# A change to a kernel

A Trainium2 kernel in Tile for eight cores. Each change is traced through the code before it is run; then its result is given, and at the end why.

## The inputs

From the reference program:

~~~python
D_MODEL = 1024
BATCH = 1
SEQ = 1024
DEPTH = 2
N_MIXERS = 2
N_LRU_LAYERS = (DEPTH + 1) // 2
N_SB_LAYERS = DEPTH // 2
LRU_HEADS = max(4, D_MODEL // 64)
LRU_BLOCK = max(16, (((4 * D_MODEL) // 3) // LRU_HEADS) // 16 * 16)
LRU_WIDTH = LRU_HEADS * LRU_BLOCK
LRU_C = 8.0
CONV_WIDTH = 4
SB_HEAD_DIM = 64
SB_HEADS = max(4, D_MODEL // SB_HEAD_DIM)
SB_WIDTH = SB_HEADS * SB_HEAD_DIM
Q_BLOCK = 128
RMS_EPS = 1e-6
kernel_name = "hybrid_rglru_stickbreaking_trunk"
_drawn_inputs = setup_float32
def setup_float32(seed: int = 0) -> dict:
    key = jax.random.key(0)
    ks = jax.random.split(key, 12)
    f32 = jnp.float32
    x = jax.random.normal(ks[0], (BATCH, SEQ, D_MODEL), f32)
    norm_g = 1.0 + 0.02 * jax.random.normal(ks[1], (DEPTH, D_MODEL), f32)
    final_norm_g = 1.0 + 0.02 * jax.random.normal(ks[2], (D_MODEL,), f32)
    lru_w_in = jax.random.normal(ks[3], (N_LRU_LAYERS, D_MODEL, 2 * LRU_WIDTH), f32) * D_MODEL ** -0.5
    lru_conv_w = jax.random.normal(ks[4], (N_LRU_LAYERS, CONV_WIDTH, LRU_WIDTH), f32) * CONV_WIDTH ** -0.5
    lru_conv_b = 0.01 * jax.random.normal(ks[5], (N_LRU_LAYERS, LRU_WIDTH), f32)
    lru_w_gates = jax.random.normal(ks[6], (N_LRU_LAYERS, LRU_HEADS, LRU_BLOCK, 2 * LRU_BLOCK), f32) * LRU_BLOCK ** -0.5
    lru_b_gates = 0.01 * jax.random.normal(ks[7], (N_LRU_LAYERS, LRU_HEADS, 2 * LRU_BLOCK), f32)
    u = jax.random.uniform(ks[8], (N_LRU_LAYERS, LRU_WIDTH), f32, minval=0.9, maxval=0.999)
    a0 = u ** (1.0 / LRU_C)
    lru_lambda = jnp.log(a0) - jnp.log1p(-a0)
    lru_w_out = jax.random.normal(ks[9], (N_LRU_LAYERS, LRU_WIDTH, D_MODEL), f32) * LRU_WIDTH ** -0.5
    sb_w_in = jax.random.normal(ks[10], (N_SB_LAYERS, D_MODEL, 4 * SB_WIDTH), f32) * D_MODEL ** -0.5
    sb_w_out = jax.random.normal(ks[11], (N_SB_LAYERS, SB_WIDTH, D_MODEL), f32) * SB_WIDTH ** -0.5
    return {"x": x, "norm_g": norm_g, "final_norm_g": final_norm_g,
            "lru_w_in": lru_w_in, "lru_conv_w": lru_conv_w, "lru_conv_b": lru_conv_b,
            "lru_w_gates": lru_w_gates, "lru_b_gates": lru_b_gates, "lru_lambda": lru_lambda,
            "lru_w_out": lru_w_out, "sb_w_in": sb_w_in, "sb_w_out": sb_w_out}
def setup_float32(seed=0):
    import zlib
    import numpy as np
    out = dict(_drawn_inputs(seed))
    spreads = {}
    factors = {'norm_g': 3.594, 'final_norm_g': 2.784, 'lru_b_gates': 8.0}
    for name, (base, spread) in spreads.items():
        noise = np.random.default_rng([zlib.crc32(name.encode()), seed]).standard_normal(out[name].shape)
        drawn = base * np.exp(spread * noise) if base else spread * noise
        out[name] = __import__('jax').numpy.asarray(drawn.astype(out[name].dtype))
    for name, factor in factors.items():
        out[name] = (out[name] * factor).astype(out[name].dtype)
    return out
def setup_inputs():
    return {k: jnp.asarray(v).astype(jnp.bfloat16) for k, v in setup_float32(0).items()}
~~~

## The kernel

This version passes the check below.

~~~python
from concourse import mybir
import concourse.bass as bass
from concourse.libnrt import (
    TRN2_NUM_CORES_PER_NODE,
    PhysicalAddress,
    get_dma_mask_from_physical,
    logical_to_physical_core_id,
)
BF = mybir.dt.bfloat16
F32 = mybir.dt.float32
AF = mybir.ActivationFunctionType
OP = mybir.AluOpType
GROUPS = [list(range(8))]
ALL = ("core_a", "core_b", "hbm")
EPS = 1e-6
BIG = 30000.0
def input_shard_spec():
    return {
        "lru_conv_w": (None, None, ALL),
        "lru_conv_b": (None, ALL),
        "lru_w_gates": (None, ALL, None, None),
        "lru_b_gates": (None, ALL, None),
        "lru_lambda": (None, ALL),
    }
def kernel(tc, ins, outs):
    nc = tc.nc
    V, S, G, T, SY = nc.vector, nc.scalar, nc.gpsimd, nc.tensor, nc.sync
    out = outs[0][0]
    x = ins["x"][0]
    from contextlib import ExitStack
    es = ExitStack()
    with es:
        wp = es.enter_context(tc.sbuf_pool(name="wp", bufs=1))
        wo1 = wp.tile([128, 10, 1024], BF, name="wo1")
        wo2 = wp.tile([128, 8, 1024], BF, name="wo2")
        sbw = wp.tile([128, 8, 512], BF, name="sbw")
        sbr = sbw
        h2T = [[wp.tile([128, 8, 2, 128], BF, name=f"h2T{f}{i}") for i in range(2)] for f in range(2)]
        rB = [wp.tile([128, 8, 65], F32, name=f"rB{f}") for f in range(2)]
        rbo = [wp.tile([128, 65], F32, name=f"rbo{f}") for f in range(2)]
        vr = [wp.tile([128, 4], F32, name=f"vr{f}") for f in range(2)]
        x2b = [[wp.tile([128, 256], BF, name=f"x2b{f}{i}") for i in range(2)] for f in range(2)]
        h2o = [[wp.tile([128, 2, 128], BF, name=f"h2o{f}{i}") for i in range(2)] for f in range(2)]
        xown = wp.tile([128, 2, 512], BF, name="xown")
        x2 = [wp.tile([128, 512], F32, name=f"x2{f}") for f in range(2)]
        fg = wp.tile([128, 512], BF, name="fg")
        sel2 = wp.tile([128, 128], F32, name="sel2")
        yg = [wp.tile([80, 8, 2, 64], BF, name=f"yg{f}") for f in range(2)]
        og = [wp.tile([128, 8, 64], BF, name=f"og{c}") for c in range(2)]
        ob = [wp.tile([128, 512], BF, name=f"ob{c}") for c in range(2)]
        sq2 = wp.tile([128, 512], BF, name="sq2")
        ident = wp.tile([128, 128], BF, name="ident")
        identf = wp.tile([128, 128], F32, name="identf")
        negtri = wp.tile([128, 128], BF, name="negtri")
        selw = wp.tile([128, 255], BF, name="selw")
        ygr = [wp.tile([128, 5, 2, 64], BF, name=f"ygr{f}") for f in range(2)]
        ogr = [wp.tile([128, 8, 64], BF, name=f"ogr{c}") for c in range(2)]
        kA = wp.tile([128, 2, 1024], BF, name="kA")
        qA = wp.tile([128, 2, 1024], BF, name="qA")
        mhalf = wp.tile([128, 8], F32, name="mhalf")
        stat2 = wp.tile([128, 8], F32, name="stat2")
        prm = wp.tile([128, 28], F32, name="prm")
        prmb = wp.tile([128, 28], BF, name="prmb")
        lru = ExitStack()
        lp = lru.enter_context(tc.sbuf_pool(name="lp", bufs=1))
        psm = lru.enter_context(tc.psum_pool(name="psm", bufs=5))
        pst = lru.enter_context(tc.psum_pool(name="pst", bufs=3))
        xs = [lp.tile([128, 1024], BF, name=f"x{i}") for i in range(8)]
        xT = [lp.tile([128, 8, 512], BF, name=f"xT{i}") for i in range(2)]
        wir = [lp.tile([128, 8, 160], BF, name=f"wir{i}") for i in range(2)]
        wx = lp.tile([128, 8, 2, 128], BF, name="wx")
        wc = lp.tile([128, 8, 128], BF, name="wc")
        rstdB = [lp.tile([128, 512], F32, name=f"rstdB{i}") for i in range(2)]
        xbs = [lp.tile([80, 1040], BF, name=f"xbs{i}") for i in range(2)]
        xc = [lp.tile([96, 1024], BF, name=f"xc{i}") for i in range(2)]
        wg = lp.tile([96, 2, 160], BF, name="wg")
        praw = [lp.tile([n, 128], BF, name=f"praw{i}") for i, n in enumerate((8, 2, 10, 8))]
        L = lp.tile([80, 2], F32, name="L")
        m4L = lp.tile([80, 2], F32, name="m4L")
        p2L = lp.tile([80, 2], F32, name="p2L")
        diag = lp.tile([80, 8, 80], BF, name="diag")
        ssq = [lp.tile([128, 4], F32, name=f"ssq{i}") for i in range(2)]
        rs = [lp.tile([128, 4], F32, name=f"rs{i}") for i in range(2)]
        thg = [lp.tile([80, 512], BF, name=f"thg{h}") for h in range(2)]
        junk = lp.tile([128, 512], BF, name="junk")
        sqj = lp.tile([128, 1024], BF, name="sqj")
        def quad(name, dt):
            return [[lp.tile([80, 512], dt, name=f"{name}{h}{f}") for f in range(2)] for h in range(2)]
        thr, thi, av = quad("thr", F32), quad("thi", BF), quad("av", F32)
        Wv = thr
        sg, p1, qq = quad("sg", BF), quad("p1", BF), quad("qq", BF)
        gs = [[lp.tile([96, 512], BF, name=f"gs{h}{f}") for f in range(2)] for h in range(2)]
        hh, sW = quad("hh", BF), quad("sW", BF)
        def warm(n):
            pw = psm.tile([128, 512], F32, name="pw", tag="m")
            for _ in range(n):
                T.matmul(pw[:], lhsT=junk[:, 0:128], rhs=junk[:], start=True, stop=True)
        ms = ExitStack()
        ms.enter_context(tc.manual_schedule())
        V.memset(ident[:], 1.0)
        V.memset(praw[1][:], 0.0)
        V.memset(praw[2][:], 0.0)
        V.memset(junk[:], 0.0)
        S.dma_start(out=praw[1][0:2, 0:80], in_=ins["lru_lambda"][0].rearrange("(h p) -> h p", p=80))
        S.activation(L[:], junk[0:80, 0:2], AF.Softplus)
        for i in range(4):
            SY.dma_start(out=xs[i][:], in_=x[128 * i:128 * i + 128, :])
        SY.dma_start(out=praw[0][:], in_=ins["norm_g"][0].rearrange("(k p) -> k p", p=128))
        SY.dma_start(out=praw[2][0:8, 0:80], in_=ins["lru_conv_w"][0].rearrange("k (h p) -> (k h) p", p=80))
        SY.dma_start(out=praw[2][8:10, 0:80], in_=ins["lru_conv_b"][0].rearrange("(h p) -> h p", p=80))
        pid = G.partition_id()
        G.affine_select(out=ident[:], in_=ident[:], pattern=[[1, 128]], base=0, channel_multiplier=-1,
                        compare_op=OP.is_equal, fill=0.0)
        def load_wi(p):
            G.dma_start(out=wir[p][:, :, 0:160], in_=ins["lru_w_in"][0][:, bass.ds(pid * 160 + 1280 * p, 160)].rearrange("(k p) c -> p k c", p=128))
        load_wi(0)
        load_wi(1)
        G.memset(mhalf[:], -0.5)
        G.memset(xc[0][64:96], 1.0)
        G.memset(xc[1][64:96], 1.0)
        V.memset(wx[:, :, :, 80:96], 0.0)
        def selects():
            G.memset(negtri[:], -1.0)
            G.affine_select(out=negtri[:], in_=negtri[:], pattern=[[-1, 128]], base=0, channel_multiplier=1,
                            compare_op=OP.is_gt, fill=0.0)
            for h in range(2):
                rows = slice(64 - 64 * h, 96 - 64 * h)
                G.memset(kA[rows, h], -1.0)
                G.affine_select(out=kA[rows, h].rearrange("p (j s) -> p j s", s=128),
                                in_=kA[rows, h].rearrange("p (j s) -> p j s", s=128),
                                pattern=[[-1, 8], [0, 128]], base=0, channel_multiplier=1,
                                compare_op=OP.is_gt, fill=0.0)
        def load_sbw(w):
            G.dma_start(out=sbr[:, :, 128 * w:128 * w + 128],
                        in_=ins["sb_w_in"][0][:, bass.ds(pid * 128 + 1024 * w, 128)].rearrange("(k p) c -> p k c", p=128))
        V.tensor_copy(identf[:], ident[:])
        V.tensor_copy(sel2[:], ident[:])
        V.tensor_copy(sel2[0:64, 64:128], ident[0:64, 0:64])
        V.tensor_copy(sel2[64:128, 0:64], ident[64:128, 64:128])
        V.memset(xbs[0][:, 0:3], 0.0)
        V.memset(xbs[1][:, 0:3], 0.0)
        warm(5)
        def rsqrt(dst, src, n):
            V.tensor_scalar(out=src, in0=src, scalar1=1.0 / 1024.0, scalar2=EPS, op0=OP.mult, op1=OP.add)
            G.tensor_tensor(out=dst, in0=src, in1=mhalf[:, 0:n], op=OP.pow)
        def SQ(i):
            S.activation(sqj[:], xs[i][:], AF.Square, accum_out=ssq[i // 4][:, i % 4:i % 4 + 1])
        def TR(i):
            pt = pst.tile([128, 8, 128], BF, name="pt")
            for k in range(8):
                T.transpose(pt[:, k], xs[i][:, 128 * k:128 * k + 128], ident[:])
            V.tensor_copy(xT[i // 4][:, :, 128 * (i % 4):128 * (i % 4) + 128], pt[:])
        def BC(hf):
            pb = psm.tile([128, 512], F32, name="pb", tag="m")
            for i in range(4):
                T.matmul(pb[:, 128 * i:128 * i + 128], lhsT=rs[hf][:, i:i + 1].to_broadcast([128, 128]),
                         rhs=identf[:], start=True, stop=True)
            V.tensor_copy(rstdB[hf][:], pb[:])
        lhs = {(0, 0): lambda k: wx[:, k, 0, 0:80], (0, 1): lambda k: wx[:, k, 0, 0:112], (1, 0): lambda k: wx[:, k, 1],
               (1, 1): lambda k: wx[:, k, 1, 0:112], (2, 0): lambda k: wc[:, k], (2, 1): lambda k: wc[:, k]}
        rows = {(0, 0): 80, (0, 1): 112, (1, 0): 128, (1, 1): 112, (2, 0): 128, (2, 1): 128}
        def inproj(w, hf, bc=None, ps=None, ks=range(8)):
            if ps is None:
                ps = psm.tile([128, 512], F32, name="ps", tag="m")
            for k in ks:
                T.matmul(ps[0:rows[w, hf]], lhsT=lhs[w, hf](k), rhs=xT[hf][:, k], start=(k == 0), stop=(k == 7))
                if bc is not None and k == 5:
                    BC(bc)
            return ps
        def XBE(ps, h, f):
            V.tensor_tensor(out=xbs[h][:, 3 + 512 * f:3 + 512 * f + 512], in0=ps[0:80], in1=rstdB[f][0:80], op=OP.mult)
        def GX(ps, f, h):
            V.tensor_tensor(out=gs[h][f][64:80], in0=ps[96:112], in1=rstdB[f][96:112], op=OP.mult)
        pcs = {}
        def CONV(h, f, bias=True):
            pc = psm.tile([80, 512], F32, name="pc", tag="m")
            for k in range(4):
                T.matmul(pc[:], lhsT=diag[:, 2 * k + h], rhs=xbs[h][:, 512 * f + k:512 * f + k + 512], start=(k == 0), stop=(k == 3))
            pcs[h, f] = pc
            if bias:
                BIAS(h, f)
        def BIAS(h, f):
            pc = pcs[h, f]
            V.tensor_scalar(out=xc[h][0:80, 512 * f:512 * f + 512], in0=pc[:], scalar1=prm[0:80, 18 + h:19 + h], scalar2=None, op0=OP.add)
        def GATES(h, f):
            t = slice(512 * f, 512 * f + 512)
            pr = psm.tile([80, 512], F32, name="pr", tag="m")
            T.matmul(pr[:], lhsT=wg[0:81, h, 0:80], rhs=xc[h][0:81, t], start=True, stop=True)
            pi = psm.tile([80, 512], F32, name="pi", tag="m")
            T.matmul(pi[:], lhsT=wg[0:81, h, 80:160], rhs=xc[h][0:81, t], start=True, stop=True)
            S.activation(thr[h][f][:], pr[:], AF.Tanh, scale=0.5)
            S.activation(thi[h][f][:], pi[:], AF.Tanh, scale=0.5)
            S.activation(av[h][f][:], thr[h][f][:], AF.Exp, scale=m4L[:, h:h + 1], bias=m4L[:, h:h + 1])
            S.activation(Wv[h][f][:], thr[h][f][:], AF.Tanh, scale=p2L[:, h:h + 1], bias=p2L[:, h:h + 1])
        def P1(h, f):
            t = slice(512 * f, 512 * f + 512)
            G.tensor_scalar(out=thi[h][f][:], in0=thi[h][f][:], scalar1=1.0, scalar2=1.0, op0=OP.mult, op1=OP.add)
            G.tensor_tensor(out=p1[h][f][:], in0=thi[h][f][:], in1=xc[h][0:80, t], op=OP.mult)
        def SQRT(h, f):
            S.activation(sW[h][f][:], Wv[h][f][:], AF.Sqrt, scale=0.25)
        def QQ(h, f):
            V.scalar_tensor_tensor(out=qq[h][f][:], in0=av[h][f][:], scalar=1.0, in1=p1[h][f][:], op0=OP.add, op1=OP.mult)
        def SCAN(h, f):
            V.tensor_tensor(out=qq[h][f][:], in0=sW[h][f][:], in1=qq[h][f][:], op=OP.mult)
            V.tensor_tensor_scan(out=hh[h][f][:], data0=av[h][f][:], data1=qq[h][f][:],
                                 initial=(0.0 if f == 0 else hh[h][0][:, 511:512]), op0=OP.mult, op1=OP.add)
        def GE(pg, h, f):
            r = slice(64 * h, 64 * h + 64)
            V.tensor_tensor(out=gs[h][f][0:64], in0=pg[r], in1=rstdB[f][r], op=OP.mult)
        def TG(h, f):
            if f == 0:
                S.activation(thg[h][:], gs[h][f][0:80], AF.Tanh, scale=0.5)
                G.tensor_scalar(out=thg[h][:], in0=thg[h][:], scalar1=0.5, scalar2=0.5, op0=OP.mult, op1=OP.add)
                G.tensor_tensor(out=sg[h][f][:], in0=thg[h][:], in1=gs[h][f][0:80], op=OP.mult)
            else:
                S.activation(sg[h][f][:], gs[h][f][0:80], AF.Silu)
        def YG(h, f):
            V.tensor_tensor(out=yg[f][:, :, h], in0=hh[h][f][:].rearrange("p (s t) -> p s t", t=64),
                            in1=sg[h][f][:].rearrange("p (s t) -> p s t", t=64), op=OP.mult)
        def foldsb(k):
            V.tensor_scalar(out=sbw[:, k], in0=sbr[:, k], scalar1=prm[:, 20 + k:21 + k], scalar2=None, op0=OP.mult)
        def fold(ks):
            for k in ks:
                V.tensor_scalar(out=wx[:, k, :, 0:80], in0=wir[0][:, k].rearrange("p (h c) -> p h c", h=2), scalar1=prm[:, k:k + 1],
                                scalar2=None, op0=OP.mult)
        def foldg():
            w4 = wir[1][:].rearrange("p k (h c) -> p k h c", h=2)
            for h in range(2):
                V.tensor_tensor(out=wx[:, :, 1 - h, 96:112], in0=w4[:, :, h, 64:80],
                                in1=prmb[:, 0:8].unsqueeze(2).to_broadcast([128, 8, 16]), op=OP.mult)
            V.tensor_copy(wx[:, :, 1, 112:128], wx[:, :, 0, 96:112])
        def foldc():
            w4 = wir[1][:].rearrange("p k (h c) -> p k h c", h=2)
            for k in range(8):
                G.tensor_scalar(out=wc[:, k].rearrange("p (h c) -> p h c", h=2), in0=w4[:, k, :, 0:64], scalar1=prm[:, k:k + 1],
                                scalar2=1.0, op0=OP.mult, op1=OP.mult)
        def small(i, n, lo):
            pp = psm.tile([128, n], BF, name="pp", tag="m")
            T.transpose(pp[:], praw[i][:], ident[0:n, 0:n])
            V.tensor_copy(prm[:, lo:lo + n], pp[:])
            V.tensor_copy(prmb[:, lo:lo + n], pp[:])
        for i in range(4):
            SQ(i)
            if i == 0:
                for m in range(4, 8):
                    SY.dma_start(out=xs[m][:], in_=x[128 * m:128 * m + 128, :])
                SY.dma_start(out=praw[3][:], in_=ins["norm_g"][1].rearrange("(k p) -> k p", p=128))
                SY.dma_start(out=wg[0:80], in_=ins["lru_w_gates"][0].rearrange("h i o -> i h o"))
                SY.dma_start(out=wg[80:81], in_=ins["lru_b_gates"][0].unsqueeze(0))
                for R in range(8):
                    SY.dma_start(out=wo1[16 * R:16 * R + 16],
                                 in_=ins["lru_w_out"][0][R * 160:R * 160 + 160].rearrange("(b a) d -> a b d", a=16))
            TR(i)
            if i == 0:
                small(1, 2, 8)
                S.activation(L[:], prm[0:80, 8:10], AF.Softplus, scale=-1.0)
        small(0, 8, 0)
        warm(1)
        fold(range(5))
        rsqrt(rs[0][:], ssq[0][:], 4)
        fold(range(5, 8))
        for i in range(4, 8):
            SQ(i)
        xh = x.rearrange("(f s) c -> s f c", f=2)
        for n in range(2):
            G.dma_start(out=xown[64 * n:64 * n + 64], in_=xh[bass.ds(pid * 64, 64), :, 512 * n:512 * n + 512])
        for n in range(2):
            SY.dma_start(out=fg[64 * n:64 * n + 64], in_=ins["final_norm_g"][512 * n:512 * n + 512].unsqueeze(0).to_broadcast([64, 512]))
        V.tensor_scalar(out=m4L[:], in0=L[:], scalar1=-4.0, scalar2=None, op0=OP.mult)
        V.tensor_scalar(out=p2L[:], in0=L[:], scalar1=2.0, scalar2=None, op0=OP.mult)
        x00 = inproj(0, 0)
        foldc()
        small(2, 10, 10)
        foldg()
        V.tensor_tensor(out=diag[:], in0=ident[0:80, 0:80].unsqueeze(1).to_broadcast([80, 8, 80]),
                        in1=prmb[0:80, 10:18].unsqueeze(2).to_broadcast([80, 8, 80]), op=OP.mult)
        BC(0)
        XBE(x00, 0, 0)
        x10 = inproj(1, 0)
        CONV(0, 0, False)
        XBE(x10, 1, 0)
        BIAS(0, 0)
        CONV(1, 0)
        load_sbw(0)
        load_sbw(1)
        rsqrt(rs[1][:], ssq[1][:], 4)
        GATES(0, 0)
        P1(0, 0)
        load_sbw(3)
        V.tensor_tensor(out=gs[0][0][64:96], in0=x10[96:128], in1=rstdB[0][96:128], op=OP.mult)
        TR(4)
        GATES(1, 0)
        P1(1, 0)
        gd = psm.tile([128, 512], F32, name="gd", tag="m")
        T.matmul(gd[0:16], lhsT=ident[64:96, 80:96], rhs=gs[0][0][64:96], start=True, stop=True)
        g0 = inproj(2, 0)
        V.tensor_copy(gs[1][0][64:80], gd[0:16])
        TR(5)
        BC(1)
        GE(g0, 0, 0)
        GE(g0, 1, 0)
        TR(6)
        TG(0, 0)
        TG(1, 0)
        TR(7)
        small(3, 8, 20)
        load_sbw(2)
        QQ(0, 0)
        SQRT(0, 0)
        SQRT(1, 0)
        x01 = inproj(0, 1)
        QQ(1, 0)
        SCAN(0, 0)
        YG(0, 0)
        SCAN(1, 0)
        YG(1, 0)
        XBE(x01, 0, 1)
        x11 = inproj(1, 1)
        GX(x01, 1, 1)
        XBE(x11, 1, 1)
        CONV(0, 1)
        GX(x11, 1, 0)
        g1 = inproj(2, 1)
        GATES(0, 1)
        with tc.collective(replica_groups=GROUPS, sems=8,
                           shared_outs=[t[:] for t in (*ygr, *h2T[0], *h2T[1], *rB)]) as cc:
            sA, sH, sR = cc.sems[0:2], cc.sems[2:6], cc.sems[6:8]
            def a2a1(f):
                n = cc.remote_dma_broadcast_einops(ygr[f][:], yg[f][:], remote_sem=sA[f],
                                                   rearrange="R (b a) S h t -> S (R a) b h t", sizes={"a": 16})
                cc.wait_inc(sA[f], n, acquire=[ygr[f][:]])
            def omm(f, i, po):
                for j in range(10):
                    for n in range(2):
                        T.matmul(po[64 * n:64 * n + 64], lhsT=ygr[f][:, j % 5, j // 5],
                                 rhs=wo1[:, j, 512 * n + 256 * i:512 * n + 256 * i + 256], start=(j == 0), stop=(j == 9))
                V.tensor_tensor(out=x2b[f][i][:], in0=po[:], in1=xown[:, f, 256 * i:256 * i + 256], op=OP.add)
            na = {}
            def otr(f, i, pt, eng=S):
                for k in range(2):
                    T.transpose(pt[:, k], x2b[f][i][:, 128 * k:128 * k + 128], ident[:])
                (S.copy if eng is S else V.tensor_copy)(h2o[f][i][:], pt[:])
                na[f, i] = cc.remote_dma_broadcast_einops(h2T[f][i][:], h2o[f][i][:], remote_sem=sH[2 * f + i],
                                                          repeat="R p k t -> S p R k t")
            def ostat(f, po):
                for i in range(2):
                    t = slice(256 * i, 256 * i + 256)
                    V.tensor_tensor(out=x2[f][:, t], in0=po[i][:], in1=xown[:, f, t], op=OP.add)
            def osq(f):
                S.activation(sq2[:], x2[f][:], AF.Square, accum_out=stat2[:, f:f + 1])
            def orstd(f, p1_):
                T.matmul(p1_, lhsT=sel2[:], rhs=stat2[:, f:f + 1], start=True, stop=True)
                V.tensor_scalar(out=stat2[:, f:f + 1], in0=p1_, scalar1=1.0 / 1024.0, scalar2=EPS, op0=OP.mult, op1=OP.add)
                G.tensor_tensor(out=rbo[f][:, 64:65], in0=stat2[:, f:f + 1], in1=mhalf[:, 0:1], op=OP.pow)
            def orB(f, p2_):
                T.matmul(p2_, lhsT=rbo[f][0:64, 64:65].to_broadcast([64, 128]), rhs=identf[0:64, 0:64], start=True, stop=True)
                V.tensor_copy(rbo[f][:, 0:64], p2_)
                n = cc.remote_dma_broadcast_einops(rB[f][:], rbo[f][:], remote_sem=sR[f], repeat="R p t -> S p R t")
                cc.wait_inc(sR[f], n, acquire=[rB[f][:]])
            def hwait(f, i):
                cc.wait_inc(sH[2 * f + i], na[f, i], acquire=[h2T[f][i][:]])
            a2a1(0)
            selects()
            P1(0, 1)
            for k in (0, 1, 4, 5):
                foldsb(k)
            po0 = [psm.tile([128, 256], F32, name="po", tag="m") for _ in range(2)]
            omm(0, 0, po0[0])
            omm(0, 1, po0[1])
            otr(0, 0, pst.tile([128, 2, 128], BF, name="pt2", tag="pt"), V)
            otr(0, 1, pst.tile([128, 2, 128], BF, name="pt2", tag="pt"), V)
            ostat(0, po0)
            osq(0)
            CONV(1, 1)
            pb = psm.tile([128, 512], F32, name="pb0", tag="m")
            orstd(0, pb[:, 0:1])
            GATES(1, 1)
            pb = psm.tile([128, 512], F32, name="pb0", tag="m")
            orB(0, pb[:, 0:64])
            GE(g1, 0, 1)
            GE(g1, 1, 1)
            for k in (2, 3, 6, 7):
                foldsb(k)
            P1(1, 1)
            QQ(0, 1)
            SQRT(0, 1)
            SQRT(1, 1)
            QQ(1, 1)
            TG(0, 1)
            TG(1, 1)
            SCAN(0, 1)
            SCAN(1, 1)
            YG(0, 1)
            YG(1, 1)
            a2a1(1)
            lru.close()
            ap = es.enter_context(tc.sbuf_pool(name="ap", bufs=1))
            ar = es.enter_context(tc.sbuf_pool(name="ar", bufs=6))
            ph = ExitStack()
            pa = es.enter_context(tc.psum_pool(name="pa", bufs=2))
            pz = es.enter_context(tc.psum_pool(name="pz", bufs=2))
            pm = ph.enter_context(tc.psum_pool(name="pm", bufs=2))
            qP = ap.tile([128, 1024], BF, name="qP")
            kP = ap.tile([128, 1024], BF, name="kP")
            vT = ap.tile([128, 8, 128], BF, name="vT")
            sgt = ap.tile([128, 1024], BF, name="sgt")
            gt = ap.tile([128, 1024], BF, name="gt")
            tg = ap.tile([128, 1024], BF, name="tg")
            x3 = [ap.tile([128, 512], F32, name=f"x3{c}") for c in range(2)]
            sr = ap.tile([128, 4], F32, name="sr")
            epst = ap.tile([128, 1], F32, name="epst")
            oall = wo1[:].rearrange("p j d -> p (j d)")[:, 0:7168].rearrange("p (c r d) -> p c r d", c=2, r=7)
            V.memset(epst[:], EPS)
            def proj(w, c, i, ps):
                for k in range(2):
                    for n in range(2):
                        T.matmul(ps[:], lhsT=sbw[:, 4 * n + 2 * i + k, 128 * w:128 * w + 128], rhs=h2T[c][i][:, :, k, 64 * n:64 * n + 64],
                                 start=(i == 0 and k == 0 and n == 0), stop=(i == 1 and k == 1 and n == 1))
                return ps
            def rBc(c):
                return rB[c][:, :, 0:64]
            def c4(ap_):
                return ap_.rearrange("p (r t) -> p r t", t=64)
            def evq(ps, c):
                V.scalar_tensor_tensor(out=c4(qP[:, 512 * c:512 * c + 512]), in0=c4(ps[:]), scalar=0.125, in1=rBc(c), op0=OP.mult, op1=OP.mult)
            def evk(ps, c):
                V.tensor_tensor(out=c4(kP[:, 512 * c:512 * c + 512]), in0=c4(ps[:]), in1=rBc(c), op=OP.mult)
            def evg(ps, c):
                V.tensor_tensor(out=c4(gt[:, 512 * c:512 * c + 512]), in0=c4(ps[:]), in1=rBc(c), op=OP.mult)
            def pad(c):
                for h in range(2):
                    r = slice(64 * h, 64 * h + 64)
                    t = slice(512 * c, 512 * c + 512)
                    V.tensor_copy(qA[r, h, t], qP[r, t])
                    V.tensor_copy(kA[r, h, t], kP[r, t])
            blist = [(c, j) for c in range(2) for j in range(4 * c + 4)]
            blocks = {}
            def geom(c, j):
                lo = max(128 * j, 512 * c)
                return lo, 512 * (c + 1) - lo
            def phase1(c, j):
                lo, w = geom(c, j)
                z = pz.tile([128, 2, 512], F32, name="z", tag="z")
                for h in range(2):
                    r = slice(64 * h, 64 * h + 64)
                    T.matmul(z[:, h, 0:w], lhsT=kP[r, 128 * j:128 * j + 128], rhs=qP[r, lo:lo + w], start=True, stop=True)
                spf = ap.tile([128, 2, w], F32, name=f"spf{c}_{j}")
                sp = ap.tile([128, 2, w], BF, name=f"sp{c}_{j}")
                S.activation(spf[:], z[:, :, 0:w], AF.Softplus)
                if 128 * j >= 512 * c:
                    G.affine_select(out=sp[:, :, 0:128], in_=spf[:, :, 0:128], pattern=[[0, 2], [1, 128]], base=0,
                                    channel_multiplier=-1, compare_op=OP.is_gt, fill=0.0)
                    G.affine_select(out=spf[:, :, 0:128], in_=spf[:, :, 0:128], pattern=[[0, 2], [1, 128]], base=0,
                                    channel_multiplier=-1, compare_op=OP.is_gt, fill=BIG)
                else:
                    G.tensor_copy(sp[:], spf[:])
                blocks[c, j] = (spf, sp)
            def sp1(c, j):
                lo, w = geom(c, j)
                spf, sp = blocks[c, j]
                if 128 * j >= 512 * c and w > 128:
                    V.tensor_copy(sp[:, :, 128:w], spf[:, :, 128:w])
            pR = {}
            def rsum(c):
                pR = pa.tile([128, 512], F32, name="pR", tag="av")
                m = 2 * c + 2
                for j in range(m):
                    for g in range(2):
                        for h in range(2):
                            o = 64 - 64 * h + 32 * g
                            i = j + m * g
                            lo, w = geom(c, i)
                            T.matmul(pR[o:o + 32, 512 - w:512], lhsT=selw[:, 127 - i:159 - i], rhs=blocks[c, i][1][:, h],
                                     start=(j == 0), stop=(j == m - 1))
                for h in range(2):
                    o = 64 - 64 * h
                    if c == 0:
                        V.tensor_copy(qA[o:o + 32, h, 0:256], pR[o:o + 32, 0:256])
                        V.tensor_copy(qA[o:o + 64, h, 256:512], pR[o:o + 64, 256:512])
                    else:
                        V.tensor_copy(qA[o:o + 64, h, 512:1024], pR[o:o + 64])
            pv = {}
            def vproj(j):
                c = j // 4
                if j % 4 == 0:
                    pv[c] = pa.tile([128, 4, 128], F32, name="pv", tag="av")
                m = 0
                for i in range(2):
                    for k in range(2):
                        for n in range(2):
                            for o in range(2):
                                T.matmul(pv[c][64 * o:64 * o + 64, j % 4], lhsT=h2T[c][i][:, 2 * (j % 4) + o, k, 64 * n:64 * n + 64],
                                         rhs=sbw[:, 4 * n + 2 * i + k, 256:384], start=(m == 0), stop=(m == 7))
                            m += 1
            def vev(c):
                V.tensor_copy(vr[c][0:64], rB[c][0:64, 0::2, 64])
                V.tensor_copy(vr[c][64:128], rB[c][64:128, 1::2, 64])
                V.tensor_tensor(out=vT[:, 4 * c:4 * c + 4], in0=pv[c][:], in1=vr[c][:].unsqueeze(2).to_broadcast([128, 4, 128]), op=OP.mult)
            hwait(0, 0)
            hwait(0, 1)
            q0 = pm.tile([128, 512], F32, name="pq", tag="mm")
            k0 = pm.tile([128, 512], F32, name="pq", tag="mm")
            g0 = pa.tile([128, 512], F32, name="pg", tag="av")
            for i in range(2):
                for w, ps in ((0, q0), (1, k0), (3, g0)):
                    proj(w, 0, i, ps)
            evq(q0, 0)
            evk(k0, 0)
            evg(g0, 0)
            V.memset(qA[:], 0.0)
            for j in range(4):
                vproj(j)
            phase1(0, 0)
            phase1(0, 1)
            po1 = [pm.tile([128, 512], F32, name="po1", tag="mm")[:, 0:256] for i in range(2)]
            omm(1, 0, po1[0])
            omm(1, 1, po1[1])
            vev(0)
            zt = pa.tile([128, 2, 512], BF, name="pt1", tag="av")
            for i in range(2):
                otr(1, i, zt[:, i, 0:256].rearrange("p (k t) -> p k t", k=2), V)
            ostat(1, po1)
            osq(1)
            sp1(0, 0)
            sp1(0, 1)
            phase1(0, 2)
            phase1(0, 3)
            pad(0)
            V.memset(selw[:], 0.0)
            V.memset(selw[:, 127:128], 1.0)
            pb = pa.tile([128, 512], F32, name="pb1", tag="av")
            orstd(1, pb[:, 0:1])
            sp1(0, 2)
            hwait(1, 0)
            hwait(1, 1)
            q1 = pm.tile([128, 512], F32, name="pq", tag="mm")
            k1 = pm.tile([128, 512], F32, name="pq", tag="mm")
            proj(0, 1, 0, q1)
            proj(1, 1, 0, k1)
            orB(1, pb[:, 64:128])
            sp1(0, 3)
            for h in range(2):
                o = 64 - 64 * h
                V.tensor_copy(kA[o + 32:o + 64, h], kA[o:o + 32, h])
            G.dma_start(out=wo2[:], in_=ins["sb_w_out"][0].rearrange("(k p) d -> p k d", p=128))
        with tc.collective(replica_groups=GROUPS, sems=5, shared_outs=[*(t[:] for t in ogr), oall]) as cc:
            sO, sF = cc.sems[0:2], cc.sems[2:5]
            proj(0, 1, 1, q1)
            proj(1, 1, 1, k1)
            evq(q1, 1)
            evk(k1, 1)
            for j in range(4, 8):
                vproj(j)
            rsum(0)
            phase1(1, 0)
            phase1(1, 1)
            vev(1)
            g1 = pa.tile([128, 512], F32, name="pg", tag="av")
            for i in range(2):
                proj(3, 1, i, g1)
                for j in range(2 * i + 2, 2 * i + 4):
                    phase1(1, j)
            evg(g1, 1)
            pad(1)
            for j in range(4, 8):
                phase1(1, j)
                sp1(1, j)
            pav, zs = {}, []
            def scores(c, j):
                lo, w = geom(c, j)
                spf, sp = blocks[c, j]
                z = (pz, pz, pz3)[len(zs) % 3].tile([128, 2, 512], F32, name="z2", tag="z")
                zs.append(z)
                for h in range(2):
                    T.matmul(z[:, h, 0:w], lhsT=kA[:, h, 128 * j:128 * j + 128], rhs=qA[:, h, lo:lo + w], start=True, stop=False)
                    T.matmul(z[:, h, 0:w], lhsT=negtri[:], rhs=sp[:, h], start=False, stop=True)
                V.tensor_tensor(out=spf[:], in0=z[:, :, 0:w], in1=spf[:], op=OP.subtract)
                att = ar.tile([128, 2, 512], BF, name="att")
                S.activation(att[:, :, 0:w], spf[:], AF.Exp)
                blocks[c, j] = att
            def av_(c, j):
                lo, w = geom(c, j)
                if c not in pav:
                    pav[c] = pa.tile([128, 512], F32, name="pav", tag="av")
                for h in range(2):
                    T.matmul(pav[c][64 * h:64 * h + 64, 512 - w:512], lhsT=vT[:, j, 64 * h:64 * h + 64], rhs=blocks[c, j][:, h, 0:w],
                             start=(j == 0), stop=(j == 4 * c + 3))
            def ogout(c):
                t = slice(512 * c, 512 * c + 512)
                V.tensor_tensor(out=og[c][:].rearrange("p s t -> p (s t)"), in0=pav[c][:], in1=sgt[:, t], op=OP.mult)
                n = cc.remote_dma_broadcast_einops(ogr[c][:], og[c][:], remote_sem=sO[c], rearrange="R p S t -> S p R t")
                cc.wait_inc(sO[c], n, acquire=[ogr[c][:]])
            def gate(c):
                t = slice(512 * c, 512 * c + 512)
                S.activation(tg[:, t], gt[:, t], AF.Tanh, scale=0.5)
                G.tensor_scalar(out=tg[:, t], in0=tg[:, t], scalar1=0.5, scalar2=0.5, op0=OP.mult, op1=OP.add)
                G.tensor_tensor(out=sgt[:, t], in0=tg[:, t], in1=gt[:, t], op=OP.mult)
            ph.close()
            pz3 = es.enter_context(tc.psum_pool(name="pz3", bufs=1))
            order = [(0, j) for j in range(4)] + [(1, j) for j in range(8)]
            def S_(*idx):
                for i in idx:
                    scores(*order[i])
            def A_(*idx):
                for i in idx:
                    av_(*order[i])
            gate(0)
            S_(0, 1)
            rsum(1)
            S_(2)
            gate(1)
            S_(3)
            A_(0)
            S_(4, 5)
            A_(1, 2)
            S_(6, 7)
            A_(3, 4)
            ogout(0)
            S_(8, 9)
            A_(5, 6)
            S_(10, 11)
            A_(7, 8, 9, 10, 11)
            ogout(1)
            def o2mm(c, po, lo, w):
                for R in range(8):
                    for n in range(2):
                        T.matmul(po[64 * n:64 * n + 64], lhsT=ogr[c][:, R], rhs=wo2[:, R, 512 * n + lo:512 * n + lo + w],
                                 start=(R == 0), stop=(R == 7))
                t = slice(lo, lo + w)
                V.tensor_tensor(out=x3[c][:, t], in0=po, in1=x2[c][:, t], op=OP.add)
            def arms(m, sends, waited):
                for arm in tc.SwitchCoreId([mybir.EngineType.Pool], n=TRN2_NUM_CORES_PER_NODE):
                    rank = arm.logical % 8
                    first = arm.logical - rank
                    phys = [logical_to_physical_core_id(first + r, arm.node_id_4, trn_type="TRN2") for r in range(8)]
                    masks = [get_dma_mask_from_physical(p, phys[0]) for p in phys]
                    if rank == 0:
                        if m == 0:
                            cc.wait_entry_barrier(synchronizes=[oall])
                        c, lo, w = waited
                        cc.wait_inc(sF[m], sum(bin(k).count("1") for k in masks[1:]), acquire=[oall[:, c, :, lo:lo + w]])
                    else:
                        pa_ = PhysicalAddress.from_phys(phys[0], node_id=arm.node_id_4)
                        for sem, c, lo, w in sends:
                            cc.remote_dma(oall[:, c, rank - 1, lo:lo + w], ob[c][:, lo:lo + w], remote_sem=sF[sem],
                                          pid=pa_.pnc, routing_id=pa_.rid, dma_engine_mask=masks[rank])
            def store(c, lo, w):
                for n in range(2):
                    d = slice(512 * n + lo, 512 * n + lo + w)
                    SY.dma_start(out=out[512 * c + 64:512 * c + 512, d].rearrange("(r t) d -> t r d", t=64),
                                 in_=oall[64 * n:64 * n + 64, c, :, lo:lo + w])
            def own(c):
                for n in range(2):
                    SY.dma_start(out=out[512 * c:512 * c + 64, 512 * n:512 * n + 512], in_=ob[c][64 * n:64 * n + 64])
            po = pa.tile([128, 512], F32, name="po2", tag="av")
            o2mm(0, po[:], 0, 512)
            S.activation(sr[:, 2:3], epst[:], AF.Sqrt)
            S.activation(sq2[:], x3[0][:], AF.Square, accum_out=stat2[:, 4:5])
            pb = pz3.tile([128, 2, 512], F32, name="pb3", tag="z")
            T.matmul(pb[:, 0, 0:1], lhsT=sel2[:], rhs=stat2[:, 4:5], start=True, stop=True)
            S.activation(sr[:, 0:1], pb[:, 0, 0:1], AF.Sqrt, bias=epst[:], scale=1.0 / 1024.0)
            V.reciprocal(sr[:, 1:2], sr[:, 0:1])
            V.scalar_tensor_tensor(out=ob[0][:], in0=x3[0][:], scalar=sr[:, 1:2], in1=fg[:], op0=OP.mult, op1=OP.mult)
            for i in range(2):
                t = slice(256 * i, 256 * i + 256)
                po = pz.tile([128, 2, 512], F32, name="po3", tag="z")
                o2mm(1, po[:, 0, 0:256], 256 * i, 256)
                S.activation(sq2[:, t], x3[1][:, t], AF.Square, accum_out=stat2[:, 5 + i:6 + i])
            V.tensor_tensor(out=x3[1][:, 0:256], in0=x3[1][:, 0:256], in1=fg[:, 0:256], op=OP.mult)
            for i in range(2):
                T.matmul(pb[:, 1, 0:1], lhsT=sel2[:], rhs=stat2[:, 5 + i:6 + i], start=(i == 0), stop=(i == 1))
            S.activation(sr[:, 2:3], pb[:, 1, 0:1], AF.Sqrt, bias=epst[:], scale=1.0 / 1024.0)
            V.reciprocal(sr[:, 3:4], sr[:, 2:3])
            V.tensor_scalar(out=ob[1][:, 0:256], in0=x3[1][:, 0:256], scalar1=sr[:, 3:4], scalar2=None, op0=OP.mult)
            V.scalar_tensor_tensor(out=ob[1][:, 256:512], in0=x3[1][:, 256:512], scalar=sr[:, 3:4], in1=fg[:, 256:512], op0=OP.mult, op1=OP.mult)
            arms(0, [(0, 0, 0, 512)], (0, 0, 512))
            arms(1, [(1, 1, 0, 256), (2, 1, 256, 256)], (1, 0, 256))
            arms(2, [], (1, 256, 256))
        own(0)
        own(1)
        store(0, 0, 512)
        store(1, 0, 256)
        store(1, 256, 256)
        ms.close()
~~~

## The check

Each version is built for the chip and then run in the instruction-level simulator with its race detector on. The run must end, and the outputs must be finite and agree with the reference within bounds. A version can fail by a data race, a semaphore race, a deadlock, NaN or inf, wrong values, a read of memory that it has not written, or a refusal by the build. The simulator fills memory that was never written with NaN and refuses most reads of bytes that still belong to an earlier tile. Tile gives a tile its slot at its first write; tiles of one tag take their slots in the order in which the code first writes them, while other ready work may be reordered; a deadlock over slots is found when the kernel is built.

## Change 1, to the kernel above

~~~diff
--- before.py
+++ after.py
@@ -109,6 +109,7 @@
         SY.dma_start(out=praw[2][0:8, 0:80], in_=ins["lru_conv_w"][0].rearrange("k (h p) -> (k h) p", p=80))
         SY.dma_start(out=praw[2][8:10, 0:80], in_=ins["lru_conv_b"][0].rearrange("(h p) -> h p", p=80))
         pid = G.partition_id()
+        pids = SY.partition_id()
         G.affine_select(out=ident[:], in_=ident[:], pattern=[[1, 128]], base=0, channel_multiplier=-1,
                         compare_op=OP.is_equal, fill=0.0)
         def load_wi(p):
@@ -182,7 +183,7 @@
         def BIAS(h, f):
             pc = pcs[h, f]
             V.tensor_scalar(out=xc[h][0:80, 512 * f:512 * f + 512], in0=pc[:], scalar1=prm[0:80, 18 + h:19 + h], scalar2=None, op0=OP.add)
-        def GATES(h, f):
+        def GATES(h, f, mid=None):
             t = slice(512 * f, 512 * f + 512)
             pr = psm.tile([80, 512], F32, name="pr", tag="m")
             T.matmul(pr[:], lhsT=wg[0:81, h, 0:80], rhs=xc[h][0:81, t], start=True, stop=True)
@@ -190,6 +191,8 @@
             T.matmul(pi[:], lhsT=wg[0:81, h, 80:160], rhs=xc[h][0:81, t], start=True, stop=True)
             S.activation(thr[h][f][:], pr[:], AF.Tanh, scale=0.5)
             S.activation(thi[h][f][:], pi[:], AF.Tanh, scale=0.5)
+            if mid:
+                mid()
             S.activation(av[h][f][:], thr[h][f][:], AF.Exp, scale=m4L[:, h:h + 1], bias=m4L[:, h:h + 1])
             S.activation(Wv[h][f][:], thr[h][f][:], AF.Tanh, scale=p2L[:, h:h + 1], bias=p2L[:, h:h + 1])
         def P1(h, f):
@@ -364,21 +367,20 @@
             P1(0, 1)
             for k in (0, 1, 4, 5):
                 foldsb(k)
+            GE(g1, 0, 1)
+            GE(g1, 1, 1)
+            CONV(1, 1)
             po0 = [psm.tile([128, 256], F32, name="po", tag="m") for _ in range(2)]
             omm(0, 0, po0[0])
             omm(0, 1, po0[1])
+            ostat(0, po0)
+            GATES(1, 1, lambda: osq(0))
             otr(0, 0, pst.tile([128, 2, 128], BF, name="pt2", tag="pt"), V)
             otr(0, 1, pst.tile([128, 2, 128], BF, name="pt2", tag="pt"), V)
-            ostat(0, po0)
-            osq(0)
-            CONV(1, 1)
             pb = psm.tile([128, 512], F32, name="pb0", tag="m")
             orstd(0, pb[:, 0:1])
-            GATES(1, 1)
             pb = psm.tile([128, 512], F32, name="pb0", tag="m")
             orB(0, pb[:, 0:64])
-            GE(g1, 0, 1)
-            GE(g1, 1, 1)
             for k in (2, 3, 6, 7):
                 foldsb(k)
             P1(1, 1)
@@ -515,12 +517,12 @@
             po1 = [pm.tile([128, 512], F32, name="po1", tag="mm")[:, 0:256] for i in range(2)]
             omm(1, 0, po1[0])
             omm(1, 1, po1[1])
-            vev(0)
             zt = pa.tile([128, 2, 512], BF, name="pt1", tag="av")
             for i in range(2):
                 otr(1, i, zt[:, i, 0:256].rearrange("p (k t) -> p k t", k=2), V)
             ostat(1, po1)
             osq(1)
+            vev(0)
             sp1(0, 0)
             sp1(0, 1)
             phase1(0, 2)
@@ -551,10 +553,9 @@
             evk(k1, 1)
             for j in range(4, 8):
                 vproj(j)
-            rsum(0)
+            vev(1)
             phase1(1, 0)
             phase1(1, 1)
-            vev(1)
             g1 = pa.tile([128, 512], F32, name="pg", tag="av")
             for i in range(2):
                 proj(3, 1, i, g1)
@@ -562,7 +563,10 @@
                     phase1(1, j)
             evg(g1, 1)
             pad(1)
-            for j in range(4, 8):
+            rsum(0)
+            sp1(1, 4)
+            sp1(1, 5)
+            for j in range(6, 8):
                 phase1(1, j)
                 sp1(1, j)
             pav, zs = {}, []
@@ -676,9 +680,10 @@
             arms(0, [(0, 0, 0, 512)], (0, 0, 512))
             arms(1, [(1, 1, 0, 256), (2, 1, 256, 256)], (1, 0, 256))
             arms(2, [], (1, 256, 256))
-        own(0)
-        own(1)
-        store(0, 0, 512)
-        store(1, 0, 256)
-        store(1, 256, 256)
+        with tc.If(pids == 0):
+            own(0)
+            store(0, 0, 512)
+            own(1)
+            store(1, 0, 256)
+            store(1, 256, 256)
         ms.close()
~~~

### Trace

1. The diff, hunk by hunk.
   - `pids = SY.partition_id()`: a new value on the sync engine.
   - `GATES` gains `mid`, called on the page between the two Tanh activations and the Exp.
   - In the first collective, `GE(g1, ..)` and `CONV(1, 1)` move before `po0`. `ostat(0)` and `GATES(1, 1)` with `osq(0)` inside move before `otr`, and `orstd`/`orB` follow (psm tag "m", 5 slots).
   - `vev(0)` moves after `osq(1)` (pa tag "av", 2 slots).
   - `rsum(0)` moves from before `phase1(1, 0)` to after `pad(1)`, and `vev(1)` moves up.
   - The loop over `j` 4..7 becomes `sp1(1, 4)`, `sp1(1, 5)` and a loop over 6, 7.
   - The output DMAs move under `tc.If(pids == 0)`, in a new order.

2. psm slots. Do five slots of tag "m" suffice in the new order? By first write: x01, x11, pc(0,1), g1, pr, pi, then pc(1,1), po0[0], po0[1], pr, pi, pb0, pb0.
   - For pc(1,1) it is enough that x11 is released: `XBE(x11, 1, 1)` and `GX(x11, 1, 0)` are earlier on VectorE.
   - For po0[1] it is enough that g1 is released too: both `GE(g1, ..)` now precede `omm(0, 1, ..)`.
   - The second pr needs at most the Tanh of `GATES(0, 1)`, earlier on ScalarE.
   - The first pb0 needs at most BIAS(1,1) besides, and the second pb0 at most `ostat(0)`, which reads `po0[0]`; both are earlier on VectorE.
   
   Every release is written before its taker.

3. Cross-engine order there. Can the in-order queues form a cycle?
   - TensorE: CONV(1,1), omm twice, GATES matmuls, transposes, sel2 matmul, rB matmul.
   - VectorE: foldsb, GE, GE, BIAS(1,1), x2b add twice, ostat twice, h2o copies, stat2, rbo copy.
   - ScalarE: Tanh, Tanh, Square, Exp, Tanh.
   
   BIAS waits only for CONV. The x2b adds wait for omm. The GATES matmuls wait for BIAS, which VectorE runs before the adds. The Square waits for ostat, which waits for omm alone. The transposes wait for x2b. Each edge points backwards in the written order, so no cycle.

4. Does `osq(0)` in `mid` disturb GATES? `Wv = thr`, so Exp must read `thr` before the last Tanh overwrites it; that pair remains in order. `osq` reads `x2[0]`, written by the preceding `ostat(0, po0)`, and writes `sq2` and `stat2[:, 0:1]`. None is a GATES buffer. The other GATES calls pass `mid=None`.

5. GE moved early: `gs[h][1][0:64]` is written from g1, while `GX` wrote rows 64:80. TG(0,1) and TG(1,1) still come later. `rstdB[1]` came from BC(1). CONV(1,1) reads `xbs[1]` columns 512..1026: the last three of the first half come from `XBE(x10, 1, 0)`, the rest from `XBE(x11, 1, 1)`. All are written earlier.

6. Remote sends. `otr(0,0)`, `otr(0,1)`, then the rB send keep their relative order. `hwait(0, i)` reads `na[0, i]`, set in `otr`, and remains later. `sH[0]`, `sH[1]` and `sR[0]` keep one send and one wait each, so no count changes.

7. `vev(0)` and tag "av". g0 takes slot A, pv[0] takes B, zt wants A. A is released by `evg(g0, 0)`, earlier, so zt does not need `vev(0)`. pb1 next takes A again, freed by the h2o copies of zt, which precede both `vev(0)` and `orstd(1, pb...)` on VectorE. VectorE reaches `vev(0)` after the h2o copies and ostat, which need only omm and the transposes. vT[0:4] is first read in `A_(0)`. Closed.

8. The later "av" chain. pv[1] takes B after `vev(0)`; g1 takes A after orB's copy of `pb[:, 64:128]`; pR of `rsum(0)` takes B after `vev(1)`; pR of `rsum(1)` takes A after `evg(g1, 1)`; pav[0] takes B after rsum(0)'s copies; pav[1] takes A after rsum(1)'s. po2 takes B after `ogout(0)`. `vev(1)` needs `rB[1]`, whose wait stands in `orB(1)` and which `evq(q1, 1)` already reads before it.

9. `rsum(0)` later: its `qA` writes are `[o:o+32]` or `[o:o+64]` with o = 64 for h=0 and 0 for h=1, columns 0:512. `pad(1)` writes the complementary rows in columns 512:1024, so they are disjoint. It reads `blocks[0, j][1]` for j 0..3, all completed by `sp1(0, 3)`. `scores(0, 0)` is the first reader of those qA columns and comes later.

10. Are blocks (1,4) and (1,5) still produced? The g1 loop runs `range(2 * i + 2, 2 * i + 4)`: i=0 gives 2, 3 and i=1 gives 4, 5. So the old loop over 4..7 rebuilt 4 and 5, and only the repeat disappears. For (1,4), lo=512, w=512: affine_select writes sp columns 0:128 and `sp1` writes 128:512. For (1,5), w=384, sp1 writes 128:384. For (1,7), w=128, so `sp1` copies nothing and the affine fills all. For 0..3 the full `G.tensor_copy` fills sp. No hole.

11. The If. `arms` makes rank 0 wait on `sF[m]` with acquire of each oall slice, and other ranks send to `phys[0]`. Only core 0 receives all seven blocks, so only its output can be whole; on the other ranks `oall` holds remains of `wo1`, and their stores were meaningless already. For a check that the earlier version passes, core 0's tensor must be the compared one. Inside the branch, own(0) and own(1) cover rows 0:64 and 512:576 and all 1024 columns; the stores cover the other 448 rows of each half in columns 0:512, then 0:256 and 256:512 per n. All is written once.

12. Does the branch hold its operands' waits? `ob` comes from VectorE, and `oall` is acquired on Pool in the arms, outside the If. The dependency tracking sees the DMAs as readers in the block. All its instructions are on SY, where `pids` lives. Whether the builder's `==` on that value and an If under `manual_schedule` are accepted is not shown by the printed lines; nothing printed contradicts it.

13. Forecast: the slot chains and queue orders close, and the dropped phase1 calls were repeats. The riskiest new access is the store of `oall` under the If, closed by the `cc.wait_inc(sF[m], ...)` acquires that precede it for the same core. The residual doubt is the builder's handling of the If. A pass is expected.

Verdict before the run: it passes the check (chance of passing: 79 in 100).

### Result

The version passed the check.

## Why change 1 passed

A near version read memory that it had not written, or went out of bounds:

~~~text
concourse.bass_interp.WorkerFailure: Worker process crashed during simulation: 1 (exit code 1), 2 (exit code 1), 3 (exit code 1), 4 (exit code 1), 5 (exit code 1), 6 (exit code 1), 7 (exit code 1), 8 (exit code 1)
Worker 1 raised RuntimeError: Attempt to read data for sbuf tensor x20_119 (id: 28) accessed memory that's uninitialized
(The other workers' errors are in this exception's `raised`, and on stderr.)
~~~

From that version to this one:

~~~diff
--- before.py
+++ after.py
@@ -374,8 +374,8 @@
             omm(0, 0, po0[0])
             omm(0, 1, po0[1])
+            ostat(0, po0)
             GATES(1, 1, lambda: osq(0))
             otr(0, 0, pst.tile([128, 2, 128], BF, name="pt2", tag="pt"), V)
             otr(0, 1, pst.tile([128, 2, 128], BF, name="pt2", tag="pt"), V)
-            ostat(0, po0)
             pb = psm.tile([128, 512], F32, name="pb0", tag="m")
             orstd(0, pb[:, 0:1])
~~~

The easiest place to break is `GATES(1, 1, lambda: osq(0))`. `osq(0)` runs `S.activation(sq2[:], x2[f][:], AF.Square, ...)`, and the only earlier writer of `x2[0]` is `ostat(0, po0)`, two VectorE adds into columns 0:256 and 256:512. In the passing version `ostat(0, po0)` is written one line before that call, so both adds are traced first and the Square is made to wait for them.

The near version differs only there: `ostat(0, po0)` stands after `GATES(1, 1, lambda: osq(0))` and both `otr` calls. The Square is then written before any write of `x2[0]`, so there is no earlier write for it to depend on. The message names `x20_119`, which is the tile `name=f"x2{f}"` with f=0, as uninitialized data; worker 1 is the one printed. The message names no instruction, but this Square is the only read of `x2[0]` that the near version writes before `ostat(0, po0)`, and the two versions differ in nothing else.

The deciding rule comes from the code and the message: a tile's reader must follow its writer in written order. In the kernel before the change, `ostat(0, po0)` directly preceded `osq(0)`.

The move is also free of a queue cycle: `ostat` reads only `po0` and `xown`, and both `omm` calls precede it.

On a chip. No chip run of this version is shown, and a pass in the simulator leaves that open.

The trace in hindsight. The forecast was right. Step 4 decided it: `osq` reads `x2[0]`, "written by the preceding `ostat(0, po0)`", exactly the order the near version breaks. Step 3 adds that the Square waits for `ostat` and that no cycle follows.

Step 8's chain closes. Recounted from g0 in A: pv[0] B, zt A, pb1 A, pv[1] B, g1 A, pR B, pR A, pav[0] B, pav[1] A, po2 B, as written.

Step 12 is false where it says that `oall` is acquired on Pool: `cc.wait_inc` without blocking executes nothing and holds no engine, in an arm too. It declares the count, and the later stores on SY that read `oall` are what wait for it; after the join they wait for the largest count over the arms.

The result settles step 12's doubt: the build accepts `tc.If(pids == 0)` here. Step 11's inference that core 0's output is the one compared fits the pass.

To carry over. When a read is moved into a callback inside another helper, find the call site and check that every writer of its operands is written above that call, here `ostat(0, po0)` above `GATES(1, 1, lambda: osq(0))`.
